# A change to a kernel

A Trainium2 kernel in raw Bass. Each change is traced through the code before it is run; then its result is given, and at the end why.

## The inputs

From the reference program:

~~~python
D_MODEL = 1024
BATCH = 1
SEQ = 512
DEPTH = 2
DEC_BATCH = 8
DEC_SEQ = 4
PAST_LEN = 256
PAGE_SIZE = 128
N_A = DEPTH // 2
N_B = DEPTH - N_A
MEM_TOKENS = 256
MEM_HEADS = 4
MEM_HEAD_DIM = D_MODEL // 16
MEM_WIDTH = MEM_HEADS * MEM_HEAD_DIM
MIX_WIDTH = D_MODEL - MEM_WIDTH
POOL_WINDOWS = (2, 4, 8, 16)
POOL_GROUPS = len(POOL_WINDOWS)
GROUP_WIDTH = MIX_WIDTH // POOL_GROUPS
POOL_HIST = max(POOL_WINDOWS) - 1
DIFF_HEAD_DIM = 64
DIFF_HEADS = MIX_WIDTH // (2 * DIFF_HEAD_DIM)
DIFF_V_DIM = 2 * DIFF_HEAD_DIM
D_FF = 4 * D_MODEL
ROPE_THETA = 10000.0
Q_BLOCK = 128
RMS_EPS = 1e-6
NEG_INF = -1e30
kernel_name = "yoco_pool_diffattn_mem_decoder_step"
~~~

The reference program's inputs, by name, type and shape:

~~~text
x_prompt: float32 [1, 512, 1024]
x_sample: float32 [8, 4, 1024]
state_pool: float32 [1, 8, 15, 768]
cache_mem_k: float32 [2, 8, 256, 4, 64]
cache_mem_v: float32 [2, 8, 256, 4, 64]
cache_k: float32 [20, 128, 6, 2, 64]
cache_v: float32 [20, 128, 6, 128]
page_table: int32 [8, 2]
mem_prompt: float32 [1, 256, 1024]
norm1: float32 [2, 1024]
norm2: float32 [2, 1024]
final_norm: float32 [1024]
kv_norm: float32 [1024]
mem_norm: float32 [1024]
w_in: float32 [2, 1024, 1024]
w_out: float32 [2, 1024, 1024]
w_mem_k: float32 [2, 1024, 256]
w_mem_v: float32 [2, 1024, 256]
w_pool: float32 [1, 4, 192, 192]
pool_scale: float32 [1, 768]
w_k: float32 [1024, 768]
w_v: float32 [1024, 768]
lambda_q1: float32 [1, 64]
lambda_k1: float32 [1, 64]
lambda_q2: float32 [1, 64]
lambda_k2: float32 [1, 64]
subln: float32 [1, 128]
w_mlp1: float32 [2, 1024, 4096]
w_mlp2: float32 [2, 4096, 1024]
~~~

## The kernel

This version passes the check below. Parts that the changes do not touch are left out, as marked.

~~~python
import concourse.bass as bass
from concourse import mybir
from contextlib import ExitStack
import math
import numpy as np
D = 1024
P = 128
KT = D // P
PROMPT, REQS, STEPS = 512, 8, 4
SAMPLE = REQS * STEPS
TOK = PROMPT + SAMPLE
HALF = TOK // 2
# ... lines 13 to 34 left out
KQ = KT // 2
# ... lines 36 to 55 left out
G_MEM, G_IN0, G_MLP0, G_IN1, G_KV, G_MLP1, G_FINAL = range(7)
# ... lines 57 to 61 left out
GROUP = 40
# ... lines 63 to 79 left out
        for c in range(REQS // 2):
            heads.insert(DECODE_AT[c], ("decode", c, 0))
        items += heads
    return items
ITEMS = attention_items(0) + attention_items(1)
# ... lines 85 to 91 stand in the diff
    F32, F32R, I32 = mybir.dt.float32, mybir.dt.float32r, mybir.dt.int32
    ALU, ACT, AX = mybir.AluOpType, mybir.ActivationFunctionType, mybir.AxisListType
    ctx = ExitStack()
    with ctx:
        base = nc.sbuf_base
# ... lines 97 to 109 left out
        X = new("residual", [P, KT, TOK])
# ... lines 111 to 114 left out
        Z = place("projected", [P, KT, TOK], F32, z_at)
# ... lines 116 to 122 left out
        rms = new("inv_rms", [P, TOK])
# ... lines 124 to 150 left out
        mixed_tokens = place("mixed_tokens", [P, 3, 2, KQ, HALF], F32R, kv_at)
        mixed_raw = place("mixed_tokens_raw", [P, 3, 2, KQ, HALF], F32, kv_at)
        up_a = place("up_weights_a", [P, 4, 2, D // 2], F32R, z_at)
        up_b_at = kv_at + 24 * KQ * HALF
# ... lines 155 to 169 left out
        ps = ctx.enter_context(nc.psum_tensor("psum", [P, 8, 512], F32))
        ident = con[:, K_IDENT:K_IDENT + P]
        causal = con[:, K_CAUSAL:K_CAUSAL + P]
        def gain(g, k):
            return par[:, C_GAIN + g * KT + k:C_GAIN + g * KT + k + 1]
# ... lines 175 to 186 left out
        def sem(name):
            return ctx.enter_context(nc.semaphore(name))
# ... lines 189 to 215 left out
        decode_mixed, decode_copied = sem("decode_mixed"), sem("decode_copied")
        memdec_mixed, memdec_copied = sem("memdec_mixed"), sem("memdec_copied")
        sub_mean = sem("sub_mean")
        sub_root, sub_rms, sub_mm = sem("sub_root"), sem("sub_rms"), sem("sub_mm")
        sub_sample, sample_lo = sem("sub_sample"), sem("sample_lo")
# ... lines 221 to 227 stand in the diff
        tok_mixed, late_hi, late_lo = sem("tok_mixed"), sem("late_hi"), sem("late_lo")
        up_sum, up_hi, up_lo = sem("up_sum"), sem("up_hi"), sem("up_lo")
        up_done, up_copied, up_read = sem("up_done"), sem("up_copied"), sem("up_read")
        up_joined = sem("up_joined")
        even_done, even_out = sem("even_done"), sem("even_out")
# ... lines 233 to 237 left out
        class Order:
            def __init__(self, eng, s):
                self.eng, self.sem, self.n = eng, s, 0
            def step(self, ins):
                self.n += 1
                ins.then_inc(self.sem, 1)
            def settle(self):
                self.eng.wait_ge(self.sem, self.n)
            def chain(self, ins):
                self.step(ins)
                self.settle()
# ... lines 249 to 252 left out
        def half(hf):
            return slice(CUT, TOK) if hf else slice(0, CUT)
# ... lines 255 to 258 left out
        def half_rms(hf):
            return ps[:, 4 + hf, 0:half_cols(hf)]
# ... lines 261 to 276 left out
        def up_tokens(h2, q, r, kk):
            first, second = slice(0, HALF), slice(HALF, TOK)
            if q in (0, 1):
                return h2[:, r, kk, first if q == 0 else second]
            if q in (4, 5):
                return h2[:, r, KQ + kk, first if q == 4 else second]
            return mixed_tokens[:, {2: 0, 3: 1, 6: 2}[q], r, kk, :]
# ... lines 284 to 306 left out
        EARLY_DONE = FIRST_HEAD + ITEMS[FIRST_HEAD:].index(("diff", EARLY_HEADS - 1, QT - 1)) + 3
# ... lines 308 to 316 left out
        def _(sp):
            def load(u, first):
                s = u % RAW
                if not first:
                    sp.wait_ge(weight_lo, u - RAW + 1)
                n = unit_cols(u)
                sp.dma_start(raw[:, s, 0:n], weights[u][:, 0:n]).then_inc(raw_loaded[s], 16)
            def load_units(a, b):
# ... lines 325 to 328 left out
                if turns > 1:
                    with sp.Fori(0, turns) as t:
                        for s in range(RAW):
                            u = t * RAW + (a + s)
                            sp.wait_ge(weight_lo, u - RAW + 1)
                            sp.dma_start(raw[:, s, :], weights[u]).then_inc(raw_loaded[s], 16)
# ... lines 335 to 338 left out
            def load_mlp(u0):
                for n in range(PAIRS):
                    for c in range(2):
                        u, m = u0 + pair_unit(n) + c, 2 * n + c
                        sp.wait_ge(weight_lo, u - RAW + 1)
                        sp.dma_start(raw[:, u % RAW, :], weights[u0 + 2 * KT * (m // KT) + m % KT])\
# ... lines 345 to 349 left out
            def load_down(u0, d):
# ... lines 351 to 353 left out
                sp.wait_ge(weight_lo, u - RAW + 1)
                sp.dma_start(raw[:, u % RAW, :].rearrange("p (m c) -> p m c", m=2),
                             weights[m:m + 2, :, part].rearrange("m p c -> p m c")).then_inc(raw_loaded[u % RAW], 16)
            def load_chunks(n):
                at = DEC.index(n)
                if n == DEC[4]:
                    sp.wait_ge(k_roped, 1)
                    sp.wait_ge(q_roped, 1)
                c0 = chunk_of(n)
                for part, mem_part, pages_part, loaded, used in ((0, memK, cacheK, k_loaded, scored),
                                                                 (1, memV, cacheV, v_loaded, mixed)):
                    if at >= 1:
                        sp.wait_ge(used, DEC[at - 1] + 1)
                    for c in (c0, c0 + 1):
                        s = c % 2
                        kind, l, i = chunks[c]
                        if kind == "mem":
                            sp.dma_start(kv[:, s, part, 0:1024], mem_part[l, i]).then_inc(loaded[s], 16)
                        else:
                            for g in range(PAGES):
                                page = sp.value_load(pg[0:1, PAGES * i + g:PAGES * i + g + 1], min_val=0,
                                                     max_val=cacheK.shape[0] - 1)
                                sp.dma_start(kv[:, s, part, g * 768:(g + 1) * 768], pages_part[page])\
                                    .then_inc(loaded[s], 16)
            sp.dma_start(par[:, :], params).then_inc(par_loaded, 16)
            sp.dma_start(memX[:, 0:KT // 2, :], memT[:, 0:KT // 2, :]).then_inc(memx_loaded, 16)
            load_units(0, 1)
            sp.dma_start(memX[:, KT // 2:KT, :], memT[:, KT // 2:KT, :]).then_inc(memx_loaded_late, 16)
            load_units(1, 2)
            sp.dma_start(X[:, :, :], xT).then_inc(x_loaded, 16)
            load_units(2, 4)
            sp.dma_start(con[:, :], consts).then_inc(con_loaded, 16)
            sp.dma_start(pg[:, :], pages).then_inc(pg_loaded, 16)
            load_units(4, 12)
            sp.dma_start(histb[:, :, :, :], hist).then_inc(hist_loaded, 16)
            sp.wait_ge(norm_lo, KT)
            sp.wait_ge(sq_ready, KT)
# ... lines 391 to 395 left out
            sp.wait_ge(unit_done, U_MLP0 + pair_unit(PAIRS - 1) + 2)
# ... lines 397 to 400 left out
            sp.wait_ge(mixed, DEC[3] + 1)
            sp.dma_start(rope[:, :, :], ropes).then_inc(rope_loaded, 16)
            load_units(U_K + 3, U_OUT1 + HL)
            sp.wait_ge(pg_loaded, 16)
            for n in DEC[4:]:
                load_chunks(n)
# ... lines 407 to 413 stand in the diff
        def _(pe):
            def unit(u, j, act, kts=tuple(range(KT)), cols=TOK, ready=None, base_kt=0, first=False, mid=None, late=None):
                pe.wait_ge(weight_lo, u + 1)
                if not first:
                    pe.wait_ge(unit_out, u - PS + 1)
                n = cols // 2 if cols == TOK else cols
                for q, k in enumerate(kts):
                    if ready:
                        ready(k)
                    if mid and q == len(kts) // 2:
                        mid()
# ... lines 425 to 427 left out
                    for wr, ar in ((0, 0), (0, 1), (1, 0)):
                        for hf in range(cols // n):
# ... lines 430 to 433 left out
            def norm_sum(r, cols=TOK):
                pe.wait_ge(sq_summed, (KT - 1) * (r + 1))
                n = cols // 2 if cols == TOK else cols
                for hf in range(cols // n):
# ... lines 438 to 440 left out
            def final_norm(hf):
                pe.wait_ge(sq_summed, (KT - 1) * (R_FINAL + 1) - 1)
                pe.wait_ge(sq_ready, KT * (R_FINAL + 1) + hf)
                for c, t in enumerate(STAT_AT[hf]):
                    at = ps[:, 6 + hf, c:c + 1]
                    pe.matmul(at, sq_sum[:, t:t + P], ones[:, 0:1], start=True, stop=False)
                    mm = pe.matmul(at, SQ[:, (KT - 1) % 2, t:t + P], ones[:, 0:1], start=False, stop=True)
                mm.then_inc(norm_mm, 1)
            def final_spread(hf):
                pe.wait_ge(rms_ready, R_FINAL + hf + 1)
                for c, t in enumerate(STAT_AT[hf]):
                    new = c * P
                    skip = half(hf).start + new - t
                    mm = pe.matmul(ps[:, 4 + hf, new:new + P - skip], half_stats(hf)[:, c:c + 1].to_broadcast([P, P]),
                                   ident[:, skip:P], start=True, stop=True)
                mm.then_inc(rms_spread, 1)
            def normed(g):
                return lambda k: pe.wait_ge(norm_lo, KT * g + k + 1)
            def mlp(u0, h2, hidden, g, r, final=False):
                l = int(r == R_MLP1)
                def up_pair(n):
                    pair = pair_index(l, n)
                    for q in range(7):
# ... lines 464 to 481 left out
                        for kk in range(KQ):
                            if n == FIRST_DOWN and q == 2:
                                pe.wait_ge(tok_lo, KQ * l + kk + 1)
                            for wr, ar in ((0, 0), (0, 1), (1, 0)):
                                mm = pe.matmul(up_bank(UP_BANK[q]), up_split(q)[:, wr, lo_of(kk)],
                                               up_tokens(h2, q, ar, kk),
                                               start=(kk == 0 and wr == 0 and ar == 0),
                                               stop=(kk == KQ - 1 and wr == 1))
                        if q < SUMS:
# ... lines 491 to 499 stand in the diff
                        for wr, ar in ((0, 0), (0, 1), (1, 0)):
                            for bank, part in zip(at, cols):
                                mm = pe.matmul(ps[:, bank, 0:part.stop - part.start], w(wr),
                                               hidden[:, ar, 4 * (c % 2) + kk, part],
                                               start=(kk == 0 and wr == 0 and ar == 0),
                                               stop=(kk == KQ - 1 and wr == 1))
                    return mm
                tokens = (slice(0, HALF), slice(HALF, TOK))
                def down(d):
                    pe.wait_ge(weight_lo, u0 + down_unit(d) + 1)
                    if d:
                        pe.wait_ge(even_out, DOWNS * l + d)
                    else:
                        pe.wait_ge(unit_out, u0 + PLAIN)
                    down_rows(d, 0, tokens, (0, 1)).then_inc(even_done, 1)
# ... lines 515 to 525 stand in the diff
                    pe.wait_ge(weight_lo, u0 + j + 1)
                    pe.wait_ge(unit_out, u0 + j - PS + 1)
                    for k in PLAIN_ORDER:
                        if j == 0:
                            pe.wait_ge(norm_lo, KT * g + k + 1)
                        if j == 0 and k < KQ:
                            pe.wait_ge(late_lo, KQ * l + k + 1)
                        for wr, ar in ((0, 0), (0, 1), (1, 0)):
                            for hf in range(2):
                                act = hidden[:, ar, KQ + k, 0:HALF] if hf and k < KQ else h2[:, ar, k, tokens[hf]]
# ... lines 536 to 551 left out
            def scores(n):
# ... lines 553 to 561 left out
                if kind == "mem":
                    for hh in range(2):
                        lane = slice(64 * hh, 64 * hh + 64)
                        mm = pe.matmul(sc[:, hh, 0:MEM], Z[lane, 6 + a, i * P:(i + 1) * P], memKT[lane, l, a, :],
# ... lines 566 to 575 left out
                elif kind == "diff":
                    for j in range(2):
                        lane = slice(64 * j, 64 * j + 64)
                        pe.matmul(sc[:, j, 0:(i + 1) * P], Z[lane, a, i * P:(i + 1) * P],
# ... lines 580 to 672 left out
            def memdec_turn(n):
                pe.wait_ge(memdec_copied, MEMDEC.index(n) + 1)
# ... lines 675 to 678 left out
            def decode_turn(n):
                pe.wait_ge(decode_copied, DECODE.index(n) + 1)
# ... lines 681 to 713 left out
            def cat_ready(k):
                if k >= 6:
                    pe.wait_ge(cat_lo, 1)
                else:
                    pe.wait_ge(unit_out, U_POOL + POOL_OUT.index(k) + 1)
# ... lines 719 to 733 left out
            for j in range(KT):
                mid = (lambda: scores(0) if j == 2 else memory_step(0, 2 * (j - 3))) if j >= 2 else None
# ... lines 736 to 752 left out
            for j, o in enumerate(POOL_OUT):
                pair = o // 3
                kts = [3 * pair + k for k in ((0, 1), (0, 1, 2), (1, 2))[o % 3]]
                pe.wait_ge(mix_lo, max(POOL_TILES.index(k) for k in kts) + 1)
# ... lines 757 to 760 left out
            for j in range(KT):
                mid = (lambda: scores(L0_ITEMS) if j == 2 else memory_step(L0_ITEMS, 2 * (j - 3))) if j >= 2 else None
# ... lines 763 to 770 left out
            for j in range(MIXT):
                unit(U_K + j, j, B, ready=normed(G_KV) if j == 0 else None,
                     mid=(lambda: mix(FIRST_HEAD - 1)) if j == 0 else None)
# ... lines 774 to 835 left out
        def _(act):
            own = Order(act, act_order)
            def weight_high(u, s, turn_value, first=False):
# ... lines 839 to 842 left out
                act.activation(split[:, s % HL, 0, 0:n], raw[:, s, 0:n], ACT.Copy).then_inc(weight_hi, 1)
# ... lines 844 to 846 left out
            def norm_high(g, k, src, dst):
                act.activation(dst, src, ACT.Copy, scale=gain(g, k)).then_inc(norm_hi, 1)
            def square(r, k, src, cols):
                if k >= 2 or r:
                    act.wait_ge(sq_summed, (KT - 1) * r + (max(k - 2, 1) if k >= 2 else 0))
                act.activation(SQ[:, k % 2, 0:cols], src, ACT.Square).then_inc(sq_ready, 1)
# ... lines 853 to 863 left out
            def residual_tokens(u, k, r, dst, raw_tokens):
                act.wait_ge(unit_out, u + 1)
                act.wait_ge(tok_raw, KT * (r == R_MLP1) + k + 1)
                if k < KQ:
                    act.activation(dst[:, 0, k, 0:HALF], T[:, k, 0:HALF], ACT.Copy)
                    act.activation(dst[:, 0, k, HALF:TOK], raw_tokens[:, k, HALF:TOK], ACT.Copy).then_inc(norm_hi, 1)
                else:
                    act.activation(dst[:, 0, k, :], raw_tokens[:, k, :], ACT.Copy).then_inc(norm_hi, 1)
                square(r, k, X[:, k, :], TOK)
            def late_tokens(u0, hidden):
                act.wait_ge(unit_done, u0)
                for k in range(KQ):
                    act.activation(hidden[:, 0, KQ + k, 0:HALF], T[:, k, HALF:TOK], ACT.Copy).then_inc(late_hi, 1)
            def up_high(u0, i, n, q):
# ... lines 878 to 887 left out
                if q < SUMS:
                    if l or n > FIRST_DOWN:
                        act.wait_ge(up_done, pair * SUMS + (q + 1 - SUMS))
                    act.activation(up_split(q)[:, 0, :], up_source(q, s), ACT.Copy).then_inc(up_hi, 1)
                else:
                    if n > FIRST_DOWN:
                        act.wait_ge(unit_done, i * 16 + (u0 + pair_unit(n - 1) + 2))
                    act.activation(up_split(q)[:, 0, :], up_source(q, s), ACT.Copy).then_inc(weight_hi, 2)
            def mlp(u0, hidden, r, nr, gs):
                l = int(u0 == U_MLP1)
                def down_high(i, d):
# ... lines 899 to 901 left out
                    act.activation(split[:, d % HL, 0, :], raw[:, u % RAW, :], ACT.Copy).then_inc(weight_hi, 1)
# ... lines 903 to 917 left out
                def step(i, n):
                    more = n < PAIRS - 1
                    down_high(i, 2 * n - 4)
                    act.wait_ge(up_done, i * (4 * SUMS) + (pair_index(l, n) * SUMS + 1))
                    act.activation(up_part[:, 0, :], up_bank(BANK_A), ACT.Copy).then_inc(up_copied, 1)
                    down_high(i, 2 * n - 3)
                    for q in range(SUMS if more else 0):
                        if q == SUMS - 1:
                            hidden_high(i, n, 0)
                            hidden_high(i, n, 1)
                        up_high(u0, i, n + 1, q)
                    if more:
                        up_high(u0, i, n + 1, 6)
                    else:
                        hidden_high(i, n, 0)
                        hidden_high(i, n, 1)
                if l == 0:
                    act.wait_ge(pool_stored, 16)
                for k in range(KQ):
                    act.wait_ge(tok_mixed, KQ * l + k + 1)
                    act.activation(mixed_tokens[:, :, 0, k, :], mixed_raw[:, :, 1, k, :], ACT.Copy).then_inc(tok_hi, 1)
# ... lines 939 to 976 left out
            def items_copy(n):
# ... lines 978 to 982 left out
                cols = {"mem": 512, "memdec": 256, "diff": (i + 1) * P, "decode": 4 * GROUP}[kind]
# ... lines 984 to 986 left out
                act.activation(PT[n % 2][:, 0:cols], ps[:, t0, 0:cols], ACT.Copy).then_inc(copied, 1)
# ... lines 988 to 998 left out
            def head_high(h):
                act.wait_ge(sub_turned, h + 1)
                act.activation(A[:, 0, h, 0:PROMPT], ps[:, TURN_BANK[h], :], ACT.Copy, scale=gsub).then_inc(mix_hi, 1)
            def attention(n0, n1):
                items_exp(n0)
                for n in range(n0, n1 + 3):
# ... lines 1005 to 1012 left out
                    if n - 2 in DECODE:
                        act.wait_ge(decode_mixed, DECODE.index(n - 2) + 1)
                        act.activation(decode_rows(n - 2), ps[:, 7, 0:3 * P], ACT.Copy).then_inc(decode_copied, 1)
# ... lines 1016 to 1044 left out
            def memory_step(n0, at):
                items_copy(n0 + at)
                if n0 + at - 1 in MEMDEC:
                    n = n0 + at - 1
                    act.wait_ge(memdec_mixed, MEMDEC.index(n) + 1)
                    act.activation(memdec_rows(n), ps[:, 7, 0:MEM], ACT.Copy).then_inc(memdec_copied, 1)
                if at + 2 < L0_ITEMS:
                    items_exp(n0 + at + 2)
            def pool_line(q):
# ... lines 1054 to 1061 left out
                act.activation(ln[:, 16:16 + PROMPT], Z[:, o, 0:PROMPT], ACT.Copy).then_inc(line_ready, 1)
                act.activation(reqs[:, :, 0:HIST], histb[:, o, :, :], ACT.Copy).then_inc(line_ready, 1)
                act.activation(reqs[:, :, HIST:HIST + STEPS],
                               Z[:, o, PROMPT:TOK].rearrange("p (b t) -> p b t", b=REQS), ACT.Copy)\
                   .then_inc(line_ready, 1)
            def pool_high(q):
                act.wait_ge(pooled, q + 1)
                act.activation(A[:, 0, POOL_TILES[q], :], T[:, 2 + q % 2, :], ACT.Copy).then_inc(mix_hi, 1)
            for j in range(KT):
# ... lines 1071 to 1077 left out
                if j == 1:
                    act.wait_ge(memv_turned, 1)
                    for l in range(2):
                        act.activation(memVt[:, l, :, :], ps[:, 6 + l, :].rearrange("p (k f) -> p k f", k=2), ACT.Copy)\
# ... lines 1082 to 1090 left out
            def mixed_high(j):
                o = POOL_OUT[j]
                act.wait_ge(unit_done, U_POOL + j + 1)
                act.activation(halves(B[:, 0, o, :]), unit_psum(j), ACT.Copy,
# ... lines 1095 to 1103 left out
            act.activation(B[:, 0, 6:8, :], Z[:, 6:8, :], ACT.Copy).then_inc(cat_hi, 1)
# ... lines 1105 to 1115 left out
            for j in range(KT):
# ... lines 1117 to 1125 left out
                norm_high(G_KV, j, X[:, j, :], B[:, 0, j, :])
# ... lines 1127 to 1130 left out
            for j in range(MIXT + 1):
                if j < MIXT - HL:
                    high(U_V + j + HL)
                if j == 0:
                    act.wait_ge(drained, FIRST_HEAD)
                    act.activation(A[:, 0, 6:8, :], Z[:, 6:8, :], ACT.Copy).then_inc(cat_hi, 1)
                if j >= 1:
                    h = j - 1
                    act.wait_ge(v_turned, h + 1)
                    own.step(act.activation(Vt[:, :, h * P:(h + 1) * P],
                                            ps[:, 4 + 2 * (h % 2), :].rearrange("p (t e) -> p t e", t=QT), ACT.Copy))
                    act.activation(Vn[:, h * P:(h + 1) * P], ps[0:SAMPLE, 5 + 2 * (h % 2), 0:P], ACT.Copy)\
# ... lines 1143 to 1146 left out
            own.step(act.activation(SQ[:, 0, 0:NS], small[0], ACT.Square))
            act.activation(SQ[:, 1, 0:NS].rearrange("p (h t) -> p h t", h=MIXT), Z[:, 0:MIXT, PROMPT:TOK], ACT.Square,
# ... lines 1149 to 1157 left out
            act.activation(A[:, 0, 0:MIXT, PROMPT:TOK], Z[:, 0:MIXT, PROMPT:TOK], ACT.Copy, scale=gsub)\
               .then_inc(mix_hi, 1)
            for j in range(KT):
                if j == KQ:
                    act.wait_ge(k_stored, 16)
                if j == KT - 1:
                    late_tokens(U_MLP1, A)
                    high(U_OUT1 + j + HL)
                residual_tokens(U_OUT1 + j, j, R_MLP1, B, B_raw)
                if j < KT - 1:
# ... lines 1168 to 1179 stand in the diff
            def weight_rest(u, s, first=False):
                dve.wait_ge(weight_hi, u + 1)
                n = unit_cols(u)
                dve.tensor_tensor(split[:, s % HL, 1, 0:n], raw[:, s, 0:n], split[:, s % HL, 0, 0:n].bitcast(F32),
                                  ALU.subtract).then_inc(weight_lo, 1)
# ... lines 1185 to 1187 left out
            def norm_rest(g, k, src, dst):
                dve.wait_ge(norm_hi, KT * g + k + 1)
                dve.scalar_tensor_tensor(out=dst[1], in0=src, scalar=gain(g, k), in1=dst[0].bitcast(F32),
                                         op0=ALU.mult, op1=ALU.subtract).then_inc(norm_lo, 1)
            def pair_of(op, k, cols=TOK):
                return op[:, 0, k, 0:cols], op[:, 1, k, 0:cols]
            def inverse(r):
                dve.wait_ge(root_ready, r + 1)
                t = rms_mem[:, :] if r == R_MEM else rms[:, :]
# ... lines 1197 to 1199 left out
            def add_residual(u, j, o):
                dve.wait_ge(unit_done, u + 1)
                dve.tensor_tensor(halves(X[:, o, :]), unit_psum(j), halves(X[:, o, :]), ALU.add).then_inc(unit_out, 1)
            def out_units(u0, g, dst, raw_tokens, l, hidden):
                for k in range(KT):
                    if k == KT - 1:
                        for kk in range(KQ):
                            dve.wait_ge(late_hi, KQ * l + kk + 1)
                            dve.tensor_tensor(hidden[:, 1, KQ + kk, 0:HALF], T[:, kk, HALF:TOK],
                                              hidden[:, 0, KQ + kk, 0:HALF].bitcast(F32), ALU.subtract)\
# ... lines 1210 to 1212 left out
                    at = T[:, k, :] if k < KQ else raw_tokens[:, k, :]
                    ins = dve.scalar_tensor_tensor(out=at, in0=X[:, k, :], scalar=gain(g, k), in1=rms[:, :],
                                                   op0=ALU.mult, op1=ALU.mult)
                    if k < KQ:
# ... lines 1217 to 1223 left out
                    kk = k - KQ
                    if k >= KQ:
                        if l and k == KQ:
                            dve.wait_ge(k_stored, 16)
                        dve.wait_ge(tok_raw, KT * l + k + 1)
                        t2, t3, t4 = (mixed_raw[:, c, 1, kk, :] for c in range(3))
                        own.chain(dve.tensor_tensor(t3, at[:, HALF:TOK], T[:, kk, HALF:TOK], ALU.subtract))
                        own.chain(dve.tensor_tensor(t2, t3, T[:, kk, 0:HALF], ALU.add))
                        dve.tensor_tensor(t4, at[:, 0:HALF], t2, ALU.subtract).then_inc(tok_mixed, 1)
                        dve.wait_ge(tok_mixed, KQ * l + kk + 1)
                    dve.wait_ge(norm_hi, KT * g + k + 1)
                    if k < KQ:
                        dve.tensor_tensor(dst[:, 1, k, 0:HALF], at[:, 0:HALF], dst[:, 0, k, 0:HALF].bitcast(F32),
                                          ALU.subtract)
                    lanes = slice(HALF if k < KQ else 0, TOK)
# ... lines 1239 to 1241 left out
            def up_rest(u0, i, n, q):
# ... lines 1243 to 1249 left out
                ins = dve.tensor_tensor(at[:, 1, :], up_source(q, u % RAW), at[:, 0, :].bitcast(F32), ALU.subtract)
# ... lines 1251 to 1254 left out
            def mlp(u0, r, g, dst):
# ... lines 1256 to 1261 left out
                def add_even(i, d):
                    k = 2 * (d % 4)
                    dve.wait_ge(even_done, i * 8 + (DOWNS * l + d + 1))
                    dve.tensor_tensor(halves(X[:, k, :]), ps[:, 0:2, 0:HALF], halves(X[:, k, :]), ALU.add)\
                        .then_inc(even_out, 1)
                def add_odd(i, d):
                    k = 2 * (d % 4) + 1
                    dve.wait_ge(unit_done, i * 16 + (u0 + down_unit(d) + 1))
                    dve.tensor_tensor(halves(X[:, k, :]), ps[:, 2:4, 0:HALF], halves(X[:, k, :]), ALU.add)\
                        .then_inc(unit_out, 1)
                def tokens_rest(kk):
                    dve.wait_ge(tok_hi, KQ * l + kk + 1)
                    dve.tensor_tensor(mixed_tokens[:, :, 1, kk, :], mixed_raw[:, :, 1, kk, :],
                                      mixed_tokens[:, :, 0, kk, :].bitcast(F32), ALU.subtract).then_inc(tok_lo, 1)
                def plain(j):
# ... lines 1277 to 1282 left out
                    dve.scalar_tensor_tensor(out=halves(T[:, j % 2, :]), in0=unit_psum(j), scalar=0.0,
                                             in1=halves(rms[:, :]), op0=ALU.max, op1=ALU.mult).then_inc(unit_out, 1)
# ... lines 1285 to 1290 left out
                def step(i, n):
                    more = n < PAIRS - 1
                    pair = pair_index(l, n)
                    s1, s16, s165 = (up_part[:, c, :] for c in range(3))
                    t1, t2 = T[:, 0, :], T[:, 1, :]
                    d0 = 2 * n - 4
                    def ahead(*qs):
                        for q in qs if more else ():
                            up_rest(u0, i, n + 1, q)
                    down_rest(i, d0)
                    dve.wait_ge(up_copied, i * 4 + (pair + 1))
                    dve.wait_ge(up_done, i * (4 * SUMS) + (pair * SUMS + 3))
                    dve.tensor_tensor(s16, up_bank(BANK_B), s1, ALU.add).then_inc(up_joined, 1)
                    dve.wait_ge(up_joined, i * 12 + (pair * 3 + 1))
                    dve.tensor_tensor(s165, up_bank(BANK_C), s16, ALU.add).then_inc(up_read, 1)
                    down_rest(i, d0 + 1)
                    dve.wait_ge(hid_lo, i * 8 + (DOWNS * l + 2 * n))
                    dve.wait_ge(up_read, i * 12 + (pair * 3 + 1))
                    dve.wait_ge(up_done, i * (4 * SUMS) + (pair * SUMS + 4))
                    dve.tensor_tensor(s16, up_bank(BANK_D), s16, ALU.add)
                    dve.tensor_tensor(t2[:, HALF:TOK], up_bank(BANK_D), s165, ALU.add).then_inc(up_read, 1)
                    ahead(0)
                    dve.wait_ge(up_done, i * (4 * SUMS) + (pair * SUMS + 5))
                    dve.tensor_tensor(t1[:, 0:HALF], up_bank(BANK_A), s1, ALU.add).then_inc(up_read, 1)
                    ahead(1)
                    dve.wait_ge(up_done, i * (4 * SUMS) + (pair * SUMS + 6))
                    dve.tensor_tensor(t1[:, HALF:TOK], up_bank(BANK_C), s165, ALU.add).then_inc(up_joined, 1)
                    dve.wait_ge(up_joined, i * 12 + (pair * 3 + 2))
                    dve.scalar_tensor_tensor(out=t1, in0=t1, scalar=0.0, in1=rms[:, :], op0=ALU.max,
                                             op1=ALU.mult).then_inc(unit_out, 1)
                    dve.wait_ge(unit_done, i * 16 + (u0 + pair_unit(n) + 2))
                    dve.tensor_tensor(t2[:, 0:HALF], up_bank(BANK_D), s16, ALU.add).then_inc(up_joined, 1)
                    dve.wait_ge(up_joined, i * 12 + (pair * 3 + 3))
                    dve.scalar_tensor_tensor(out=t2, in0=t2, scalar=0.0, in1=rms[:, :], op0=ALU.max,
                                             op1=ALU.mult).then_inc(unit_out, 1)
                    ahead(2, 3)
                    dve.wait_ge(unit_out, i * 16 + (u0 + pair_unit(n) + 2))
                    add_even(i, d0)
                    ahead(4)
                    add_odd(i, d0)
                    ahead(5)
                    add_even(i, d0 + 1)
                    ahead(6)
                    add_odd(i, d0 + 1)
# ... lines 1335 to 1359 left out
            def items_weight(n):
# ... lines 1361 to 1372 left out
                elif kind == "diff":
# ... lines 1374 to 1376 left out
                    ins = dve.scalar_tensor_tensor(out=pr[:, 0, 0:k], in0=pr[:, 1, 0:k], scalar=ratio[:, s:s + 1],
# ... lines 1378 to 1382 left out
            def items_bias(n):
# ... lines 1384 to 1395 left out
                if kind == "diff":
                    ins = dve.scalar_tensor_tensor(out=nb[:, s, :], in0=mx[:, s, :], scalar=-SCALE, in1=exp_shift,
# ... lines 1398 to 1431 left out
            def head_factors(k0, k1, roots):
                dve.wait_ge(sub_root, roots)
                own.chain(dve.reciprocal(rr2[:, k0:k1], rr[:, k0:k1]))
                dve.tensor_tensor(rr2[:, k0:k1], rr2[:, k0:k1], keep[:, k0:k1], ALU.mult).then_inc(sub_rms, 1)
# ... lines 1436 to 1534 left out
            for j in range(KT):
# ... lines 1536 to 1538 left out
                dve.tensor_tensor(halves(Z[:, IN_ORDER[0][j], :]), unit_psum(j), halves(rms[:, :]), ALU.mult)\
# ... lines 1540 to 1567 left out
            for j in range(2, MIXT):
                rest(U_POOL + j + HL)
                mixed_rest(j)
                if j == 3:
                    dve.wait_ge(cat_hi, 1)
                    dve.tensor_tensor(B[:, 1, 6:8, :], Z[:, 6:8, :], B[:, 0, 6:8, :].bitcast(F32), ALU.subtract)\
# ... lines 1574 to 1579 left out
            for j in range(KT):
# ... lines 1581 to 1583 left out
                dve.tensor_tensor(halves(Z[:, IN_ORDER[1][j], :]), unit_psum(j), halves(rms[:, :]), ALU.mult)\
# ... lines 1585 to 1588 left out
                norm_rest(G_KV, j, X[:, j, :], pair_of(B, j))
# ... lines 1590 to 1592 left out
            for j in range(MIXT):
                dve.wait_ge(unit_done, U_K + j + 1)
                dve.tensor_tensor(halves(Kt[:, j, :]), unit_psum(j), halves(rms[:, :]), ALU.mult).then_inc(unit_out, 1)
                rest(U_K + j + HL)
            for j in range(MIXT):
# ... lines 1598 to 1600 left out
                dve.tensor_tensor(halves(T[:, j % TS, :]), unit_psum(j), halves(rms[:, :]), ALU.mult)\
# ... lines 1602 to 1606 left out
                for h in ([j] if j < 4 else [4, 5] if j == 4 else []):
                    own.step(dve.tensor_tensor(swap[:, h, :], swap[:, h, :], rope[:, 1, :], ALU.mult))
                    own.chain(dve.tensor_tensor(Kt[:, h, :], Kt[:, h, :], rope[:, 0, :], ALU.mult))
                    ins = dve.tensor_tensor(Kt[:, h, :], Kt[:, h, :], swap[:, h, :], ALU.add)
                if j == 4:
                    ins.then_inc(k_roped, 1)
                if j == 1:
                    dve.wait_ge(cat_hi, 2)
                    dve.tensor_tensor(A[:, 1, 6:8, :], Z[:, 6:8, :], A[:, 0, 6:8, :].bitcast(F32), ALU.subtract)\
                       .then_inc(cat_lo, 1)
            attention(FIRST_HEAD, len(ITEMS))
            zs = Z[:, 0:MIXT, PROMPT:TOK]
# ... lines 1619 to 1650 left out
            last = KT - 1
            def add_half(hf):
                dve.wait_ge(half_done, hf + 1)
                dve.tensor_tensor(X[:, last, half(hf)], ps[:, 2 * (last % PS) + hf, 0:half_cols(hf)], X[:, last, half(hf)],
                                  ALU.add).then_inc(half_added, 1)
# ... lines 1656 to 1675 stand in the diff
            def sum_squares(r, cols=TOK):
                if r:
                    pool.wait_ge(norm_mm, r)
                for k in range(1, KT - (r == R_FINAL)):
                    pool.wait_ge(sq_ready, KT * r + k + 1)
                    if k >= 2:
                        pool.wait_ge(sq_summed, (KT - 1) * r + k - 1)
                    a = SQ[:, 0, 0:cols] if k == 1 else sq_sum[:, 0:cols]
                    pool.tensor_tensor(sq_sum[:, 0:cols], a, SQ[:, k % 2, 0:cols], ALU.add).then_inc(sq_summed, 1)
            def up_weights(u0, i, n, which):
# ... lines 1686 to 1692 left out
                for c in which:
                    if c == 0:
# ... lines 1695 to 1697 left out
                        ins = pool.tensor_tensor(s1, a21, a22, ALU.add)
                    elif c == 1:
# ... lines 1700 to 1703 left out
                        ins = pool.tensor_tensor(s2, s1, a11, ALU.subtract)
                    elif c == 2:
                        pool.wait_ge(up_sum, pair * 4 + 2)
                        ins = pool.tensor_tensor(a21, a11, a21, ALU.subtract)
                    else:
                        pool.wait_ge(up_sum, pair * 4 + 3)
                        pool.wait_ge(up_lo, pair * SUMS + 3)
                        ins = pool.tensor_tensor(s2, a12, s2, ALU.subtract)
                    ins.then_inc(up_sum, 1)
            def mlp(u0, hidden, r):
# ... lines 1714 to 1719 left out
                def step(i, n):
                    if n < PAIRS - 1:
                        up_weights(u0, i, n + 1, (0, 1, 2))
                    for c in range(2):
                        hidden_rest(i, n, c)
                    if n < PAIRS - 1:
                        up_weights(u0, i, n + 1, (3,))
# ... lines 1727 to 1729 left out
                with pool.Fori(0, LOOPS) as i:
                    for n in range(2, 6):
                        step(i, n)
                step(0, PAIRS - 2)
                step(0, PAIRS - 1)
# ... lines 1735 to 1739 left out
            def query_blocks(layer):
                for hh in range(2):
                    lane = slice(64 * hh, 64 * hh + 64)
                    for pr in range(MEM_PAIRS):
                        c = 8 * pr + 4 * hh
                        ins = pool.tensor_copy(QbdM[lane, :, pr, c:c + STEPS],
                                               Z[lane, 6 + pr, PROMPT:TOK].rearrange("p (b t) -> p b t", b=REQS))
# ... lines 1747 to 1750 left out
            own.step(pool.memset(epsc, EPS))
            own.step(pool.memset(eps_sub, EPS * SUB))
            own.step(pool.memset(exp_shift[:, 0:1], -SHIFT))
            own.step(pool.memset(exp_shift[:, 1:2], 0.0))
            own.step(pool.memset(line[:, :, 0:16], 0.0))
            own.step(pool.memset(QbdM[:, :, :, :], 0.0))
# ... lines 1757 to 1762 left out
            own.settle()
# ... lines 1764 to 1766 left out
            for q, o in enumerate(POOL_TILES):
# ... lines 1768 to 1773 left out
                for p0, p1, w in parts:
                    src, shift, n = ln, 1, 0
                    while shift < w:
# ... lines 1777 to 1779 left out
                        if n:
                            own.settle()
                        own.step(pool.tensor_tensor(dst[p0:p1, t0:EXT], src[p0:p1, t0:EXT],
                                                    src[p0:p1, t0 - shift:EXT - shift], ALU.add))
                        src, shift, n = dst, 2 * shift, n + 1
                    own.settle()
# ... lines 1786 to 1788 left out
            pool.dma_start(o_pool, Z[:, 0:MIXT, PROMPT - HIST:PROMPT]).then_inc(pool_stored, 16)
# ... lines 1790 to 1799 left out
            rotate(q_swapped, Z)
            pool.wait_ge(q_swapped, 64)
            pool.wait_ge(rope_loaded, 16)
            for h in range(HEADS):
                own.step(pool.tensor_tensor(swap[:, h, :], swap[:, h, :], rope[:, 1, :], ALU.mult))
                own.chain(pool.tensor_tensor(Z[:, h, :], Z[:, h, :], rope[:, 0, :], ALU.mult))
                ins = pool.tensor_tensor(Z[:, h, :], Z[:, h, :], swap[:, h, :], ALU.add)
                if h < HEADS - 1:
                    own.step(ins)
# ... lines 1809 to 1814 left out
            for h in range(HEADS):
                for j in range(2):
                    lane = slice(64 * j, 64 * j + 64)
                    c = 8 * h + 4 * j
                    ins = pool.tensor_copy(Qbd[lane, h, :, c:c + STEPS],
                                           Z[lane, h, PROMPT:TOK].rearrange("p (b t) -> p b t", b=REQS))
# ... lines 1821 to 1829 left out
            for n, (kind, a, i) in enumerate(ITEMS):
                if kind == "diff":
                    k = QT * a + i
                    pool.wait_ge(drained, n + 1)
                    if k >= 2:
                        pool.wait_ge(squared, k - 1)
                    pool.tensor_scalar(SQ[:, 0, k % 2 * P:k % 2 * P + P], O[:, k, :], CLAMP, -CLAMP, ALU.min, ALU.max)\
# ... lines 1837 to 1842 stand in the diff
    return nc
def _units(w):
    k, m = w.shape
    return w.reshape(k // P, P, m // P, P).transpose(2, 1, 0, 3).reshape(m // P, P, k)
def _lanes(v):
# ... lines 1848 to 1874 left out
def kernel(x_prompt, x_sample, state_pool, cache_mem_k, cache_mem_v, cache_k, cache_v, page_table, mem_prompt,
           norm1, norm2, final_norm, kv_norm, mem_norm, w_in, w_out, w_mem_k, w_mem_v, w_pool, pool_scale,
# ... lines 1877 to 1898 left out
    params = np.concatenate(
        [tile(v) for v in (a["mem_norm"], a["norm1"][0], a["norm2"][0], a["norm1"][1], a["kv_norm"],
                           a["norm2"][1], a["final_norm"], a["pool_scale"][0], a["subln"][0])]
# ... lines 1902 to 1906 left out
    ins = {
        "x": _lanes(tokens), "mem": _lanes(a["mem_prompt"][0]),
        "hist": a["state_pool"][0].transpose(2, 0, 1).reshape(MIXT, P, REQS, HIST).transpose(1, 0, 2, 3),
        "params": params, "consts": _constants(), "angles": _angles(), "weights": weights,
        "mem_k": mem_k, "mem_v": mem_v,
        "page_k": a["cache_k"].transpose(0, 3, 4, 2, 1).reshape(n_pool, P, 768),
# ... lines 1913 to 1936 left out
~~~

## The check

Each version is built for the chip and then run in the instruction-level simulator with its race detector on. The run must end, and the outputs must be finite and agree with the reference within bounds. A version can fail by a data race, a semaphore race, a deadlock, NaN or inf, wrong values, a read of memory that it has not written, or a refusal by the build. The simulator fills memory that was never written with NaN and refuses most reads of bytes that still belong to an earlier tile.

## Change 1, to the kernel above

~~~diff
--- before.py
+++ after.py
@@ -85,7 +85,9 @@
 L0_ITEMS = len(attention_items(0))
 EARLY_HEADS = 4
 EARLY = QT * EARLY_HEADS
-Y_STORES = [(0, 0, 4), (0, 4, 8), (1, 0, 3), (1, 3, 6), (1, 6, 8)]
+OWN = (0, 1, 2, 6, 7)
+SHARED = (3, 4, 5)
+Y_STORES = [(0, 0, 3), (0, 3, 6), (0, 6, KT), (1, 0, 3), (1, 3, 6), (1, 6, KT)]
 FIRST_HEAD = 2 * L0_ITEMS
 def build(nc, xT, memT, hist, params, consts, ropes, weights, memK, memV, cacheK, cacheV, pages,
           o_y, o_pool, o_memk, o_memv, o_k, o_v, o_pools, o_vs):
@@ -221,7 +223,7 @@
         sub_scaled, sub_turned = sem("sub_scaled"), sem("sub_turned")
         const_ready, mask_ready = sem("const_ready"), sem("mask_ready")
         lam_dot, lam_exp = sem("lam_dot"), sem("lam_exp")
-        y_ready = sem("y_ready")
+        y_ready, y_pool, rms_copied = sem("y_ready"), sem("y_pool"), sem("rms_copied")
         half_done, half_added, rms_spread = sem("half_done"), sem("half_added"), sem("rms_spread")
         stored = sem("stored")
         tok_raw, tok_hi, tok_lo = sem("tok_raw"), sem("tok_hi"), sem("tok_lo")
@@ -407,7 +409,10 @@
             load_units(U_OUT1 + HL, U_MLP1)
             load_mlp(U_MLP1)
             for hf, k0, k1 in Y_STORES:
-                sp.wait_ge(y_ready, KT * hf + k1)
+                if k0 in OWN:
+                    sp.wait_ge(y_ready, len(OWN) * hf + OWN.index(k1 - 1) + 1)
+                else:
+                    sp.wait_ge(y_pool, hf + 1)
                 sp.dma_start(o_y[:, k0:k1, half(hf)], Z[:, k0:k1, half(hf)]).then_inc(stored, 16)
             sp.wait_ge(stored, 16 * len(Y_STORES))
         @block.tensor
@@ -491,9 +496,11 @@
                             mm.then_inc(up_done, 1)
                         else:
                             mm.then_inc(unit_done, 2)
-                def down_rows(d, h, cols, at):
+                def down_rows(d, h, cols, at, mid=None):
                     c = d // 4
                     for kk in range(KQ):
+                        if mid and kk == KQ - 1:
+                            mid()
                         if d % 4 == 0 and h == 0:
                             pe.wait_ge(hid_lo, DOWNS * l + 4 * c + kk + 1)
                         w = lambda wr: split[:, d % HL, wr, h * D // 2 + kk * P:h * D // 2 + (kk + 1) * P]
@@ -515,11 +522,11 @@
                     if d:
                         pe.wait_ge(unit_out, u0 + down_unit(d - 1) + 1)
                     if final and d == DOWNS - 1:
-                        for hf in range(2):
-                            down_rows(d, 1, (half(hf),), (2 + hf,)).then_inc(half_done, 1)
-                        for hf in range(2):
-                            final_norm(hf)
-                            final_spread(hf)
+                        down_rows(d, 1, (half(0),), (2,)).then_inc(half_done, 1)
+                        down_rows(d, 1, (half(1),), (3,), mid=lambda: final_norm(0)).then_inc(half_done, 1)
+                        final_spread(0)
+                        final_norm(1)
+                        final_spread(1)
                     else:
                         down_rows(d, 1, tokens, (2, 3)).then_inc(unit_done, 1)
                 def up_plain(j):
@@ -1168,12 +1175,22 @@
                     high(U_OUT1 + j + HL)
             mlp(U_MLP1, A, R_MLP1, R_FINAL, [])
             act.wait_ge(sq_summed, (KT - 1) * R_FINAL + KT - 3)
-            for hf in range(2):
+            def square_half(hf):
                 act.wait_ge(half_added, hf + 1)
                 act.activation(SQ[:, (KT - 1) % 2, half(hf)], X[:, KT - 1, half(hf)], ACT.Square).then_inc(sq_ready, 1)
+            def root_half(hf):
                 act.wait_ge(norm_mm, R_FINAL + hf + 1)
                 act.activation(half_stats(hf), ps[:, 6 + hf, 0:len(STAT_AT[hf])], ACT.Sqrt, bias=epsc, scale=1.0 / D)\
                    .then_inc(root_ready, 1)
+            def rms_half(hf):
+                act.wait_ge(rms_spread, hf + 1)
+                act.activation(rms[:, half(hf)], half_rms(hf), ACT.Copy).then_inc(rms_copied, 1)
+            square_half(0)
+            root_half(0)
+            square_half(1)
+            rms_half(0)
+            root_half(1)
+            rms_half(1)
         @block.vector
         def _(dve):
             own = Order(dve, dve_order)
@@ -1656,20 +1673,19 @@
             def inverse_half(hf):
                 dve.wait_ge(root_ready, R_FINAL + hf + 1)
                 dve.reciprocal(half_stats(hf), half_stats(hf)).then_inc(rms_ready, 1)
-            def scale_rows(hf, k0, k1):
-                dve.wait_ge(rms_spread, hf + 1)
+            def scale_rows(hf, q0, q1):
+                dve.wait_ge(rms_copied, hf + 1)
                 dve.wait_ge(half_added, hf + 1)
-                for k in range(k0, k1):
+                for k in OWN[q0:q1]:
                     dve.scalar_tensor_tensor(out=Z[:, k, half(hf)], in0=X[:, k, half(hf)], scalar=gain(G_FINAL, k),
-                                             in1=half_rms(hf), op0=ALU.mult, op1=ALU.mult).then_inc(y_ready, 1)
+                                             in1=rms[:, half(hf)], op0=ALU.mult, op1=ALU.mult).then_inc(y_ready, 1)
             add_half(0)
             inverse_half(0)
-            scale_rows(0, 0, 2)
             add_half(1)
-            scale_rows(0, 2, 5)
+            scale_rows(0, 0, 4)
             inverse_half(1)
-            scale_rows(0, 5, KT)
-            scale_rows(1, 0, KT)
+            scale_rows(0, 4, 5)
+            scale_rows(1, 0, 5)
         @block.gpsimd
         def _(pool):
             own = Order(pool, pool_order)
@@ -1837,6 +1853,14 @@
                         .then_inc(clamped, 1)
             sum_squares(R_MLP1)
             mlp(U_MLP1, A, R_FINAL)
+            for k in SHARED:
+                own.step(pool.tensor_scalar(Z[:, k, :], X[:, k, :], gain(G_FINAL, k), None, ALU.mult))
+            own.settle()
+            for hf in range(2):
+                pool.wait_ge(rms_copied, hf + 1)
+                for k in SHARED:
+                    ins = pool.tensor_tensor(Z[:, k, half(hf)], Z[:, k, half(hf)], rms[:, half(hf)], ALU.mult)
+                ins.then_inc(y_pool, 1)
             for s, n in ((memk_stored, 16), (memv_stored, 16), (pool_stored, 16), (pools_stored, 16),
                          (v_stored, 32), (k_stored, 16)):
                 pool.wait_ge(s, n)
~~~

### Trace

1. The hunks, in order.
- Constants: new `OWN = (0, 1, 2, 6, 7)` and `SHARED = (3, 4, 5)`; `Y_STORES` goes from five stores to six, each three or two rows wide.
- Semaphores: new `y_pool` and `rms_copied`.
- SP: each store of `Z` to `o_y` waits on `y_ready` or `y_pool`; the final `stored` wait becomes 96.
- PE `down_rows`: new `mid` hook, called at `kk == KQ - 1` (kk = 3).
- PE final down: `final_norm(0)` moves inside the half-1 group (bank 3); banks 6, 4, 7, 5 follow.
- ACT: split into `square_half`, `root_half` and a new `rms_half`, which copies PSUM bank `4 + hf` into `rms`.
- DVE `scale_rows`: waits on `rms_copied`, reads `rms` from SBUF, rows from `OWN`; calls reordered.
- Pool: new `tensor_scalar` and `tensor_tensor` on rows 3, 4, 5 of `Z`, reading `X`, `par`, `rms`; increments `y_pool`.

2. SP counts. DVE increments `y_ready` in the order rows 0, 1, 2, 6 (values 1 to 4), row 7 (5), then half 1 rows 0, 1, 2, 6, 7 (6 to 10). Store (0,0,3): `OWN.index(2) + 1` = 3. Store (0,3,6): 3 is not in `OWN`, so `y_pool` ≥ 1. Store (0,6,8): `OWN.index(7) + 1` = 5. Half 1 gives 8, `y_pool` ≥ 2, and 10. Each semaphore has one incrementing engine. Six stores times 16 is 96. The counts agree and every row of both halves is stored once.

3. Can the new order form a cycle? PE order: half-0 group (`half_done` 1), half-1 group kk 0 to 2, `final_norm(0)`, kk 3 (`half_done` 2), `final_spread(0)`, `final_norm(1)`, `final_spread(1)`.
- `final_norm(0)` needs `sq_ready` from `square_half(0)`, which needs `half_added` 1 from `add_half(0)`, which needs only `half_done` 1.
- DVE `inverse_half(0)` needs `root_half(0)`, which needs `final_norm(0)`; neither needs half 1.
- `add_half(1)` needs `half_done` 2, given after kk 3 with no further wait. `square_half(1)` follows.
- `final_spread(0)` needs `rms_ready` from `inverse_half(0)`, issued ahead of `add_half(1)`. `rms_half(0)` follows, then `scale_rows(0, 0, 4)`.
- `final_norm(1)` needs `square_half(1)`; `root_half(1)`, `inverse_half(1)`, `final_spread(1)`, `rms_half(1)`, `scale_rows(1, 0, 5)` form one chain.

Every wait points backward along a single order, so there is no cycle.

4. Does `final_norm(0)` spoil the open accumulation in bank 3? Its `start=True` matmuls write `ps[:, 6 + hf, c:c + 1]`, bank 6. The Trainium skill, "PSUM — Partial Sum Buffer", states that a first matmul clears the written-bits only of the bank that holds its output. Bank 3 keeps its bits and kk 3 accumulates. The hook is called once, ahead of the `for wr, ar` loop.

5. PSUM sharing between engines. `add_half(0)` reads bank `2 * (7 % PS) + 0`; `PS` is defined in lines left out, and the writer's bank is 2. PE writes bank 3 meanwhile, a different bank. ACT reads bank 6 after `norm_mm`, bank 4 after `rms_spread` 1, while PE may write 7, then 5. `final_spread(1)` writes bank 5, read only by `rms_half(1)` after `rms_spread` 2. DVE no longer reads banks 4 and 5 here. No bank has two engines at once.

6. Does `final_norm(0)`, now earlier, read `SQ` columns under a write by `square_half(1)`? Before, `final_norm(0)` ran after `half_done` 2; now it runs ahead of it. `square_half(1)` follows `root_half(0)` on ACT, which waited for `norm_mm` from the last matmul of `final_norm(0)`. The read is complete first. `STAT_AT` is in lines left out; a half-1 window that reaches into half 0 finds it squared already.

7. The new write of `rms` by ACT. The last earlier readers on DVE are the `scalar_tensor_tensor(... in1=rms[:, :] ...)` lines in `step`, which increment `unit_out`. Is any still in flight? `rms_half(0)` waits on `rms_spread` 1, behind PE's `pe.wait_ge(unit_out, u0 + down_unit(d - 1) + 1)` for d = `DOWNS - 1`, and behind DVE's later `inverse_half(0)`. Those readers incremented `unit_out` at lower counts. Closed by that wait. Any Pool reader of `rms` in `hidden_rest` would be in lines left out. New readers: DVE and Pool both wait on `rms_copied` ≥ hf + 1, and the two halves are disjoint columns. Shapes: `rms[:, half(hf)]` against `ps[:, 4 + hf, 0:half_cols(hf)]`, the operand that earlier paired with `half(hf)` slices.

8. Pool reads `X[:, 3:6, :]` with no wait of its own. Who writes those rows last, and is Pool behind that write? The writers are `add_even` (row `2 * (d % 4)`) and `add_odd` (row `2 * (d % 4) + 1`). From `i * 8 + (DOWNS * l + d + 1)` with four steps of two downs per loop trip, the last four downs have d % 4 = 0 to 3: row 3 at d % 4 = 1, rows 4 and 5 at d % 4 = 2. The printed tail of Pool's `mlp` ends at `step(0, PAIRS - 1)`, and the call passes `R_FINAL` as `r`. The lines after it, 1735 to 1739, are left out, as are ACT's squares for this round. What is printed: `sum_squares` has the range `KT - (r == R_FINAL)`, so a Pool run with `R_FINAL` exists, and PE's `final_norm` waits for its count `7 * (R_FINAL + 1) - 1`. No such call stands after `mlp(U_MLP1, A, R_FINAL)`, so it runs inside that call or nowhere, and the passing count requires it. Its last trip, k = 6, waits `sq_ready` ≥ `8 * R_FINAL + 7`: ACT has squared rows 0 to 6 of the final `X`. Those squares read the finished rows, as the norm's correctness demands. Pool's new read follows that wait, so rows 3, 4, 5 are final and ordered. The squares and the Pool op only read `X`.

9. Pool writes `Z[:, 3:6, :]` earlier than DVE used to. `up_a` is placed at `z_at`, over `Z`, and PE reads it through `up_split` in the up pairs. The chain from step 8 runs back through the DVE adds to `even_done` and `unit_done` of the last downs. The Trainium skill, "TensorE: Matmul & The Clock Gate", states that matmuls start and end in program order, so the up matmuls have ended. ACT and DVE uses of `up_a` feed those matmuls. The bytes are written under the name `Z` ahead of the first read as `Z`.

10. Pool against itself. Three `own.step` writes, then `own.settle()`, then in-place multiplies: the read-after-write is closed by the settle. The three multiplies of a half touch different rows and the halves different columns. Only the last carries `then_inc(y_pool, 1)`. The Trainium skill, "GPSIMD Engine Reference", states that an instruction completes only when all eight cores have finished writing, and each core works through its own partitions instruction by instruction; the row-5 increment therefore comes after each core's share of rows 3 and 4. `order` counts continue from `own.n`.

11. Legality and values. All Pool operands (`Z`, `X`, `par`, `rms`) are fp32 in SBUF, none in PSUM; `gain` is a `[128, 1]` pointer scalar starting at partition 0. The one-op form with `None` as second scalar is new in the printed code; the Trainium skill does not say how the builder takes it. DVE's two SBUF inputs both start at partition 0. Both paths compute (X · gain) · rms in fp32. Two semaphores are added and no SBUF.

12. Weighing. No cycle, count mismatch or bank conflict is found. The riskiest new access is Pool's unwaited read of `X` rows 3 to 5 together with its overwrite of the `up_a` bytes, closed by `pool.wait_ge(sq_ready, KT * r + k + 1)` in the `R_FINAL` sum of squares. Lesser risks are a refusal of the pointer-scalar form on Pool and the single increment on `y_pool`. The forecast is that the version passes.

Verdict before the run: it passes the check (chance of passing: 72 in 100).

### Result

The version passed the check.

## Why change 1 passed

A near version failed with a data race:

~~~text
PsumBankConflict: PSUM bank conflict (core 0): DVE READ(psum) and the earlier Activation READ(psum) both use PSUM bank 4, partitions 0-31, and nothing orders them: the earlier instruction is Activation instruction #867 and engine DVE is only synchronized with Activation instructions through #865.
Prior Instruction I-12888 : ACT Activation wait:S[rms_spread]>=1 out=[dt.float32@inv_rms_58_set:[[544, 128], [1, 256]]] in=[dt.float32@psum_set+2048:[[4096, 128], [1, 256]], 0, 1, 0] func=ActivationFunctionType.Copy  update:S[rms_copied]++1
[cut]
~~~

From that version to this one:

~~~diff
--- before.py
+++ after.py
@@ -1675,9 +1675,9 @@
                 dve.reciprocal(half_stats(hf), half_stats(hf)).then_inc(rms_ready, 1)
             def scale_rows(hf, q0, q1):
-                dve.wait_ge(rms_spread, hf + 1)
+                dve.wait_ge(rms_copied, hf + 1)
                 dve.wait_ge(half_added, hf + 1)
                 for k in OWN[q0:q1]:
                     dve.scalar_tensor_tensor(out=Z[:, k, half(hf)], in0=X[:, k, half(hf)], scalar=gain(G_FINAL, k),
-                                             in1=half_rms(hf), op0=ALU.mult, op1=ALU.mult).then_inc(y_ready, 1)
+                                             in1=rms[:, half(hf)], op0=ALU.mult, op1=ALU.mult).then_inc(y_ready, 1)
             add_half(0)
             inverse_half(0)
~~~

The change adds a ScalarE reader of PSUM banks 4 and 5: `act.activation(rms[:, half(hf)], half_rms(hf), ACT.Copy)`, released by `rms_spread`. That is safe only if VectorE stops reading those banks or its reads and the copy are ordered one behind the other. In the near version `scale_rows` still had `dve.wait_ge(rms_spread, hf + 1)` and `in1=half_rms(hf)`. One increment from `final_spread(0)` then released both engines onto bank 4, with nothing between them.

The message names that pair: a DVE read and an earlier Activation Copy, I-12888, which waits `rms_spread>=1`, writes `inv_rms` and updates `rms_copied`. Its input offset 2048 is 4 × 512, bank 4. DVE was synchronized with Activation only through #865, and the copy is #867.

The rule comes from the Trainium skill, "PSUM — Partial Sum Buffer": two engines on one bank and quadrant at once collide, reads against reads included. The message agrees with it. In the kernel before the change the same DVE lines were safe because no printed ACT line read `half_rms`.

In this version `in1=rms[:, half(hf)]` moves the DVE operand to SBUF, so ACT is the only printed reader of banks 4 and 5 in the final norm. `dve.wait_ge(rms_copied, hf + 1)` orders the DVE read behind ACT's write of `rms`, and Pool has the same wait. A run on the chip: not run.

The trace in hindsight. Step 5 decided it with "DVE no longer reads banks 4 and 5 here", and step 7 closed the new `rms` reads with `rms_copied`. The `y_ready` values 3, 5, 8, 10 and the total 96 recount correctly.

Step 8 inferred the `R_FINAL` sum of squares from left-out lines, and step 9 leaned on it; steps 5, 6 and 7 rested on unprinted `PS`, `STAT_AT` and `hidden_rest`. Step 12 ranked Pool's read of `X` riskiest, while the near version failed at bank 4.

The pass settles, for the build and simulator only, the Pool pointer-scalar form, the unwaited `X` read and the single `y_pool` increment.

To carry over. When a change adds a ScalarE copy out of a PSUM bank that VectorE already reads, check that the VectorE operand moves to the SBUF copy and that its wait moves to the copy's semaphore, or that the two engines' reads of the bank are otherwise ordered. Two reads released by the same matmul semaphore still collide on the bank.
